# A change to a kernel

A Trainium2 kernel in Tile. Each change is traced through the code before it is run; then its result is given, and at the end why.

## The inputs

From the reference program:

~~~python
D_MODEL = 1024
BATCH = 1
SEQ = 512
DEPTH = 2
HEAD_DIM = 128
N_MEM_TOK = 256
MEM_HEADS = 4
MEM_W = MEM_HEADS * HEAD_DIM
A_GROUPS = ((128, 1), (512, 4), (2048, 16))
N_A_GROUPS = len(A_GROUPS)
A_HEADS = 8
A_W = A_HEADS * HEAD_DIM
B_Q_HEADS = 8
B_KV_HEADS = 2
B_GROUP = B_Q_HEADS // B_KV_HEADS
B_W = B_Q_HEADS * HEAD_DIM
B_KV_W = B_KV_HEADS * HEAD_DIM
MIX_W = A_W
BRANCH_W = MIX_W + MEM_W
IN_A = 3 * N_A_GROUPS * A_W + MEM_W + BRANCH_W
IN_B = B_W + 2 * B_KV_W + MEM_W + BRANCH_W
ROPE_THETA = 500000.0
ROT_DIM_A = HEAD_DIM // 4
AXIAL_THETA = 10000.0
GRID_W = 64
Q_BLOCK = 128
EPS = 1e-6
N_A = (DEPTH + 1) // 2
N_B = DEPTH // 2
kernel_name = 'hybrid_dilated_axial_gqa_encoder'
_drawn_inputs = setup_inputs
def setup_inputs(seed: int = 0) -> dict:
    key = jax.random.key(seed)
    ks = jax.random.split(key, 16)
    nrm = jax.random.normal
    f32 = jnp.float32
    return {
        'x': nrm(ks[0], (BATCH, SEQ, D_MODEL), f32),
        'mem': nrm(ks[1], (BATCH, N_MEM_TOK, D_MODEL), f32),
        'norm_g': 1.0 + 0.01 * nrm(ks[2], (DEPTH, D_MODEL), f32),
        'mem_norm_g': 1.0 + 0.01 * nrm(ks[3], (DEPTH, D_MODEL), f32),
        'w_mem_kv': nrm(ks[4], (DEPTH, D_MODEL, 2 * MEM_W), f32) * D_MODEL ** -0.5,
        'mem_qn_g': 1.0 + 0.01 * nrm(ks[5], (DEPTH, HEAD_DIM), f32),
        'mem_kn_g': 1.0 + 0.01 * nrm(ks[6], (DEPTH, HEAD_DIM), f32),
        'w_out': nrm(ks[7], (DEPTH, BRANCH_W, D_MODEL), f32) * BRANCH_W ** -0.5,
        'w_in_a': nrm(ks[8], (N_A, D_MODEL, IN_A), f32) * D_MODEL ** -0.5,
        'qn_a': 1.0 + 0.01 * nrm(ks[9], (N_A, N_A_GROUPS, HEAD_DIM), f32),
        'kn_a': 1.0 + 0.01 * nrm(ks[10], (N_A, N_A_GROUPS, HEAD_DIM), f32),
        'w_in_b': nrm(ks[11], (N_B, D_MODEL, IN_B), f32) * D_MODEL ** -0.5,
        'qn_b': 1.0 + 0.01 * nrm(ks[12], (N_B, HEAD_DIM), f32),
        'kn_b': 1.0 + 0.01 * nrm(ks[13], (N_B, HEAD_DIM), f32),
    }
def setup_inputs(seed=0):
    import zlib
    import numpy as np
    out = dict(_drawn_inputs(seed))
    spreads = {}
    factors = {'norm_g': 8.0,
     'mem_norm_g': 8.0,
     'mem_qn_g': 8.0,
     'mem_kn_g': 8.0,
     'qn_a': 8.0,
     'kn_a': 8.0,
     'qn_b': 8.0,
     'kn_b': 8.0}
    for name, (base, spread) in spreads.items():
        noise = np.random.default_rng([zlib.crc32(name.encode()), seed]).standard_normal(out[name].shape)
        drawn = base * np.exp(spread * noise) if base else spread * noise
        out[name] = __import__('jax').numpy.asarray(drawn.astype(out[name].dtype))
    for name, factor in factors.items():
        out[name] = (out[name] * factor).astype(out[name].dtype)
    return out
~~~

## The kernel

This version passes the check below. Parts that the changes do not touch are left out, as marked.

~~~python
import math
from contextlib import ExitStack
import numpy as np
import concourse.bass as bass
import concourse.tile as tile
from concourse import mybir
from concourse._compat import with_exitstack
F32 = mybir.dt.float32
F32R = mybir.dt.float32r
AF = mybir.ActivationFunctionType
ALU = mybir.AluOpType
AX = mybir.AxisListType
PSUM = bass.MemoryType.PSUM
DRAM = bass.MemoryType.DRAM
D, S, NM = 1024, 512, 256
EPS = 1e-6
QS = 128 ** -0.5
# ... lines 18 to 24 stand in the diff
LO_K, LO_V = (0, 5), (0, 3)
PD = 2
EO = 2, 2, 1, 2, 2, 1
YB = {"m": (2, 2), "k": (1, 1, 1), 0: (1, 2, 1), 1: (1, 2, 1)}
Y = [3, 2, 2, 2, 3, 2, 2, 1, 1, 1]
A_ORDER = "01234567mab"
PLAN = ["W2"] + ["T2"] * 2 + ["W1", "W2s"] + ["W2" if c.isdigit() else "W1" for c in A_ORDER[1:]] + ["W2"] + ["O1"] * 2 + ["T2b"] * 2 + ["W1bs"] + ["W1b"] * 6 + ["W2b"] + ["O1"] * 2
SEQ = [1, 2, 0] + list(range(3, len(PLAN)))
T4_AT = {4: 4}
T1_DMA = 17
KEEP = {"T2": 8, "T2b": 6, "O1": 6, "W1": 9, "W2": 10, "W2s": 9, "W1bs": 9, "W1b": 7, "W2b": 9}
class Driver:
    def __init__(self):
# ... lines 38 to 40 left out
        self.after = []
        self.first = []
        self.banks = []
    def release(self, gen, delay):
        self.banks.append([self.slot + delay, gen])
    def free(self):
        due = [t for t in self.banks if t[0] <= self.slot + 1]
        self.banks = [t for t in self.banks if t[0] > self.slot + 1]
        for _, gen in due:
            try:
                self.urgent.append([self.slot + 1 + max(1, next(gen)), gen])
            except StopIteration:
                pass
    def spawn(self, gen, delay=0):
        self.urgent.append([self.slot + delay, gen])
    def later(self, gen, delay=0):
        self.bulk.append([self.slot + delay, gen])
    def late(self, f):
        self.after.append(f)
    def soon(self, f):
        self.first.append(f)
    def _begin(self):
        first, self.first = self.first, []
        for f in first:
# ... lines 65 to 70 left out
    def tick(self, bulk=None):
# ... lines 72 to 76 left out
        n = bulk or BULK
        for t in self.bulk[:ACTIVE]:
# ... lines 79 to 83 left out
        self.after = []
# ... lines 85 to 91 left out
        self.after = []
    def drain(self):
        while self.urgent or self.bulk or self.first or self.banks:
            self.free()
            self.tick(ACTIVE)
@with_exitstack
def trunk_kernel(ctx: ExitStack, tc: tile.TileContext, x, mem, wall, norm_g, mem_norm_g, gcol,
                 qn_a, kn_a, qn_b, kn_b, ident_d, mask_d, tab_a, tab_b, out):
    nc = tc.nc
    V, A, G, T = nc.vector, nc.scalar, nc.gpsimd, nc.tensor
    pool = ctx.enter_context(tc.tile_pool(name="pool", bufs=1))
    small = ctx.enter_context(tc.tile_pool(name="small", bufs=8))
# ... lines 104 to 109 left out
    def m4(dt=F32, name="m4"):
        return pool.tile([128, 1024], dt, tag="m4", name=name, bufs=NM4)
    def s2(dt=F32, name="s2"):
        return pool.tile([128, 512], dt, tag="s2", name=name, bufs=NS2)
    def pj(name="pj"):
        return psum.tile([128, 512], F32, tag="pj", name=name, bufs=4)
    def at(name="at"):
        return psum.tile([128, 512], F32, tag="at", name=name, bufs=4)
    def sm(n, name):
        return small.tile([128, n], F32, tag="sm%d" % n, name=name)
    def split(hi, lo, src, act=True):
        if act:
            A.copy(hi, src)
        else:
            V.tensor_copy(hi, src)
        V.tensor_tensor(lo, src, hi.bitcast(F32), ALU.subtract)
    def mm3(o, lh, ll, rh, rl, start, stop):
        T.matmul(o, lh, rh, start=start, stop=False, skip_group_check=True)
        T.matmul(o, lh, rl, start=False, stop=False, skip_group_check=True)
        T.matmul(o, ll, rh, start=False, stop=stop, skip_group_check=True)
    def mm_early(o, a, b, c, d, start):
        T.matmul(o, a, b, start=start, stop=False, skip_group_check=True)
        T.matmul(o, c, d, start=False, stop=False, skip_group_check=True)
    def mm_late(o, a, b, stop):
        T.matmul(o, a, b, start=False, stop=stop, skip_group_check=True)
    ORDER = ("21", "11", "T1", "T2", "22", "T3", "T4")
    LOADS = (("21", "21"), ("11", "11"), ("T1", "12"), ("T2", "22"), ("22", "22"), ("T3", "12"))
    GROUPS = {"T2": (2, 2), "T2b": (2, 2), "O1": (1, 4)}
    def pieces(kind):
        return 2 * GROUPS[kind][0] if kind in GROUPS else 4 if kind in ("W1", "W1b", "W1bs") else 8
    class Weights:
        def __init__(self):
# ... lines 142 to 144 left out
            for c in SEQ:
                kind, d = PLAN[c], sum(pieces(k) for k in PLAN[:c])
                base = len(self.items)
                if kind in GROUPS:
                    units, nb = GROUPS[kind]
                    if kind == "O1":
                        n = PLAN[c - 1] == "O1"
                        for x in range(2):
                            self.items.append((c, "P", x))
                            self.last.append(g + 5)
                            self.allocs.append(((c, "P", x), d + x, kind))
# ... lines 156 to 158 left out
                        units = 0
                    for u in range(units):
                        for x in (2 * u, 2 * u + 1):
                            self.items.append((c, "P", x))
                            self.last.append(g + (u + 1) * nb - 1)
                            self.allocs.append(((c, "P", x), d, kind))
                            self.users[c, "P", x] = 1
                            d += 1
                        self.need += [base + 2 * u + 2] * nb
                    g += units * nb
                else:
                    n = 1 if kind in ("W1", "W1b", "W1bs") else 2
                    at = {k: d + i * n for i, k in enumerate(("21", "11", "12", "22"))}
                    self.allocs += [((c, k, x), at[q] + x, kind) for k, q in LOADS for x in range(n)]
                    for k in ORDER:
                        for x in range(n):
                            self.items.append((c, k, x))
                            self.last.append(g)
                            self.need.append(len(self.items))
                            if k[0] == "T":
                                self.sums.append(((c, k, x), at["11" if k == "T1" else "22"] + x))
# ... lines 180 to 186 left out
            self.tile, self.load_at, self.at, self.lo_at = {}, {}, {}, {}
# ... lines 188 to 195 left out
        def dma(self, most=9):
            while self.allocs and self.live < KEEP[self.allocs[0][2]] and most:
                most -= 1
                key, d, _ = self.allocs.pop(0)
                self.live += 1
                self.tile[key] = m4(name="wl")
                self.load_at[key] = self.g
                if key[1][0] != "T":
                    self.at[key] = self.g
                nc.sync.dma_start(self.tile[key], wall[d])
        def ripe(self, at, key, force, n=None):
            return key in at and (force or self.g - at[key] >= (LEAD if n is None else n))
        def sum(self, force=False, want=None):
            for n, (key, d) in enumerate(self.sums[:8]):
# ... lines 210 to 212 left out
                if k == "T1" and c >= T1_DMA:
                    if not self.ripe(self.load_at, key, force):
                        continue
                    G.dma_start(self.tile[key], wall[d], accum_op=ALU.add)
                elif k == "T1":
                    if not (self.ripe(self.load_at, key, force) and self.ripe(self.at, (c, "11", x), force)):
                        continue
                    V.tensor_tensor(self.tile[key], self.tile[key], self.tile[c, "11", x], ALU.add)
                    self.use((c, "11", x))
                elif k == "T2":
                    if not (self.ripe(self.load_at, key, force) and self.ripe(self.at, (c, "T1", x), force, 1 if c < T1_DMA else None)):
                        continue
                    G.dma_start(self.tile[key], self.tile[c, "T1", x], accum_op=ALU.add)
                    self.use((c, "T1", x))
                elif k == "T3":
                    if not self.ripe(self.load_at, key, force):
                        continue
                    G.dma_start(self.tile[key], wall[d], accum_op=ALU.add)
                else:
                    if not (self.ripe(self.lo_at, (c, "21", x), force, 1) and self.ripe(self.at, (c, "T2", x), force, T4_AT.get(c))):
                        continue
                    self.tile[key] = self.tile[c, "21", x]
                    G.dma_start(self.tile[key], self.tile[c, "T2", x], accum_op=ALU.add)
                    self.use((c, "T2", x))
                self.at[key] = self.g
# ... lines 238 to 240 left out
        def hi(self, force=False):
            i = self.n_hi
            if i >= len(self.items) or not self.ripe(self.at, self.items[i], force, 1 if self.items[i][1] == "T1" and self.items[i][0] < T1_DMA else None):
                return False
            if i >= RING and self.last[i - RING] > self.g - (not force and self.items[i - RING][1] != "P"):
                return False
            self.n_hi += 1
            wh = pool.tile([128, 1024], F32R, tag="wh", name="wh", bufs=RING)
            wo = pool.tile([128, 1024], F32R, tag="wo", name="wo", bufs=RING)
            A.copy(wh, self.tile[self.items[i]])
            self.hi_at.append(self.g)
            self.op.append((wh, wo))
            return True
        def lo(self):
            i = self.n_lo
            self.n_lo += 1
            wh, wo = self.op[i]
            key = self.items[i]
            V.tensor_tensor(wo, self.tile[key], wh.bitcast(F32), ALU.subtract)
            self.lo_at[key] = self.g
            self.use(key)
        def ready(self, n):
            while self.n_lo < n:
                if self.n_hi == self.n_lo:
                    key = self.items[self.n_hi]
                    if key not in self.at:
                        self.dma()
                    while key not in self.at:
                        assert self.sum(True, key) or self.sum(True), (self.g, key)
                    assert self.hi(True), (self.g, key)
                self.lo()
        def advance(self):
            self.g += 1
            for _ in range(1 if self.kinds[self.g] == "W1bs" else 2):
                if self.n_lo < self.n_hi and self.hi_at[self.n_lo] < self.g:
                    self.lo()
            self.sum()
            if self.hi():
                self.hi()
            self.dma()
            if self.g + 1 < len(self.need):
                self.ready(self.need[self.g + 1])
        def take(self):
            assert self.n_lo > self.taken, (self.g, self.taken)
# ... lines 285 to 291 stand in the diff
            for h, l in (W.take(), W.take()):
                w += [(h[:, k * 512:(k + 1) * 512], l[:, k * 512:(k + 1) * 512]) for k in range(2)]
# ... lines 294 to 301 stand in the diff
                    drv.release(evac(b, ps[b]), 2)
                W.advance()
                drv.tick()
    n_half = [0]
    PRODUCTS = (("12", 0, True), ("11", 1, True), ("S1", 0, True), ("S2", 1, False), ("S4", 0, False), ("S3", 1, False), ("22", 0, True))
    def s_chunk(n, act, ev, tokens=True, pre=None, half=False, soon=False, tight=False, place=None):
        units, per = n // 256, 1024 // n
        bank, snap = [None, None], {}
        def keep(name, u, b):
            t = snap[name, u] = place({"z": "11", "s5": "22", "s2": "12", "s3": "21"}[name], u) if place else s2(name="sn")
            A.copy(t, b)
# ... lines 313 to 317 left out
        def diff(u):
            if (u, "22") not in snap:
                c = snap[u, "22"] = snap["s5", u]
                V.tensor_tensor(c, c, snap["s3", u], ALU.subtract)
        def add(q, name, u, b):
# ... lines 323 to 325 left out
            V.tensor_tensor(t, b, t, ALU.subtract if q == "12" else ALU.add)
            yield 1
            yield from ev(q, u, t)
        after = ((keep, "z"), (add, "11", "z"), (keep, "s5"), (keep, "s2"), (add, "12", "s2"), (keep, "s3"), (add, "21", "s3"))
        for i, (a, s, fresh) in enumerate(PRODUCTS):
            while a not in act:
                drv.tick()
            if fresh:
                bank[s] = [pj() for _ in range(units)]
            for x in range(units):
                wh, wo = [t.rearrange("p (k c) -> p k c", c=n) for t in W.take()]
                ah, al = act[a][:, 0], act[a][:, 1]
                def regions():
                    for b in range(2):
                        o = bank[s][b] if units == 2 else bank[s][0][:, b * 256:(b + 1) * 256]
                        for k in range(per):
                            yield b, k, x * per + k, slice(b * 128, (b + 1) * 128), o
                for b, k, kk, bs, o in regions():
# ... lines 344 to 347 left out
                    st = fresh and kk == 0 and (units == 2 or b == 0)
# ... lines 349 to 358 left out
                W.advance()
                if x == units - 1:
                    f, *arg = after[i]
                    for u in range(units):
                        d = 2 if f is keep or tight and i == 1 else 2 + u + (units == 1 and i == 6 and not soon)
                        drv.release(f(*arg, u, bank[s][u]), d)
                drv.tick()
    def rstd_of(ss, n):
        r = sm(n, "rstd")
        e = sm(n, "mse")
        G.tensor_scalar(e, ss, EPS, None, ALU.add)
        G.tensor_tensor(r, e, half[:, 0:n], ALU.pow)
        return r
    ident = pool.tile([128, 128], F32, name="ident")
    gc = pool.tile([128, 10], F32, name="gc")
    gk = pool.tile([128, 3], F32, name="gk")
    tabs = pool.tile([128, 2048], F32, tag="tabs", name="tabs", bufs=1)
# ... lines 376 to 382 stand in the diff
    A.activation(small.tile([128, 1], F32, tag="sm1", name="warm"), half[:, 0:1], AF.Exp)
    class Act:
        def __init__(self, n):
            per = 1024 // n
            self.tiles = [[m4(F32R, "act").rearrange("p (k t) -> p k t", k=per) for _ in range(8 // per)] for _ in range(2)]
            self.part = [[t[:, k] for t in ts for k in range(per)] for ts in self.tiles]
            self.per = per
        def block(self, part, j, cs):
            return self.tiles[part][4 * j // self.per][:, 4 * j % self.per:4 * j % self.per + 4, cs]
    def norm_1(xb, both=False):
        ss = sm(2, "ss")
        for j in range(2):
            jk = s2(name="sq")
            if both and j:
                V.tensor_tensor_reduce(jk, xb[j], xb[j], 1.0 / 1024.0, 0.0, ALU.mult, ALU.add, ss[:, j:j + 1])
            else:
                A.activation(jk, xb[j], AF.Square, scale=1.0 / 32.0, accum_out=ss[:, j:j + 1])
        r, e = sm(1, "rstd"), sm(1, "mse")
        G.tensor_tensor(e, ss[:, 0:1], ss[:, 1:2], ALU.add)
        return rstd_of(e, 1)
    def norm_2(xb, r, row, js=(0, 1)):
        for j in js:
            V.scalar_tensor_tensor(xb[j], xb[j], r, row[j], ALU.mult, ALU.mult)
    def turn4(src, hi, lo, mid=None):
        p = at("xT")
        for k in range(4):
            T.transpose(p[:, k * 128:(k + 1) * 128], src[:, k * 128:(k + 1) * 128], ident)
        p = p.rearrange("p (k t) -> p k t", k=4)
        if mid:
            mid()
        if hi is not None:
            split(hi, lo, p)
        return p
    def norm_3(xb, dst, c0, j):
        cs = slice(c0, c0 + 128)
        turn4(xb[j], dst.block(0, j, cs), dst.block(1, j, cs))
# ... lines 419 to 433 stand in the diff
        full[k, c] = s2(name="f" + k).rearrange("p (k t) -> p k t", k=4)
        return full[k, c]
    def slot(H, k, c):
        if c == 0:
            part[k] = big(F32R, "h" + k).rearrange("p (a k t) -> p a k t", a=2, k=4)
        else:
            H[k] = part[k]
        cs = slice(c * 128, (c + 1) * 128)
        return part[k][:, 0, :, cs], part[k][:, 1, :, cs]
    def first_t(H, top, c):
        ps = [(k, turn4(top[j], *slot(H, k, c))) for k, j in (("12", 1), ("11", 0))]
        for k, p in ps:
            A.copy(whole(k, c), p)
    def diffs_t(H, low, c):
        f22 = whole("22", c)
        A.copy(f22, turn4(low[1], None, None))
        p = turn4(low[0], None, None)
        yield 1
        s1, s3 = whole("S1", c), whole("S3", c)
        V.tensor_tensor(s1, p, f22, ALU.subtract)
        V.tensor_tensor(s3, full["11", c], p, ALU.subtract)
        split(*slot(H, "S1", c), s1)
    def rest_t(H, c, ds, spread=False):
        def put(k, f):
            hi, lo = slot(H, k, c)
            A.copy(hi, f)
            drv.late(lambda: V.tensor_tensor(lo, f, hi.bitcast(F32), ALU.subtract))
        s1, s2_, s4, s3, f22 = [full.pop((k, c)) for k in ("S1", "11", "12", "S3", "22")]
        V.tensor_tensor(s2_, s1, s2_, ALU.subtract)
        if not spread:
            V.tensor_tensor(s4, s4, s2_, ALU.add)
        put("S2", s2_)
        if spread:
            yield ds[0] - 1
            V.tensor_tensor(s4, s4, s2_, ALU.add)
            yield 1
        else:
            yield ds[0]
        put("S4", s4)
        yield ds[1]
        put("S3", s3)
# ... lines 475 to 485 stand in the diff
        V.tensor_tensor(xn[:, 0:n], p.rearrange("p (a b) -> p a b", a=4)[:, 0:n],
                        r[:, 0:n, None].to_broadcast([128, n, 128]), ALU.mult)
        return xn
    def transpose4(xn, n=4):
        p = at("qT")
        for j in range(n):
            T.transpose(p[:, j * 128:(j + 1) * 128], xn[:, j, :], ident)
        return p.rearrange("p (a b) -> p a b", a=4)
    gq_m = [gc[:, 6 + i:7 + i] for i in range(2)]
    gk_m = [gc[:, 8 + i:9 + i] for i in range(2)]
    def halves(t):
        return [t[:, 0:512], t[:, 512:1024]]
    def row_load(name, src):
# ... lines 499 to 510 stand in the diff
        t = [m4(name="m") for _ in range(2)]
        for b in range(2):
            nc.sync.dma_start(t[b], mem[b * 128:(b + 1) * 128])
        t = [halves(v) for v in t]
        yield MEM_D
        norm_2(t[0], rm[:, 0:1], rows["m"])
        yield 1
        norm_2(t[1], rm[:, 1:2], rows["m"])
        M = Act(NM)
        for b in range(2):
            for j in range(2):
                norm_3(t[b], M, b * 128, j)
            yield 1
        Ms[layer] = M
    def put_norm(q, gain, hi, lo, wait=0):
        drv.late(lambda: A.activation(hi, q, AF.Copy, scale=gain))
        if wait:
# ... lines 528 to 539 stand in the diff
                cs = slice(b * 128, (b + 1) * 128)
                yield from put_norm(q, gk_m[layer], kt_[0][:, :, cs], kt_[1][:, :, cs], LO_K[layer])
# ... lines 542 to 553 stand in the diff
        last = max(k for k, _, _ in stages)
        for t in range(n + last):
            while ready and t < n and not ready(t):
                yield 1
            for k, f, late in stages:
                if 0 <= t - k < n:
                    if late:
                        drv.late(lambda f=f, i=t - k: f(i))
                    else:
                        f(t - k)
            yield step
    def mem_attn(qm, km, vm, put, step):
        sc, pr, pts, tp, oo = {}, {}, {}, {}, {}
        def score(i):
            h, b2 = divmod(i, 2)
            sp = sc[i] = at("sm").rearrange("p (b k) -> p b k", b=2)
            for j in range(2):
                cs = slice((2 * b2 + j) * 128, (2 * b2 + j + 1) * 128)
                mm3(sp[:, j, :], qm[h // 2][0][:, h % 2, cs], qm[h // 2][1][:, h % 2, cs], km[0][:, h, :], km[1][:, h, :], True, True)
        def top(i):
            pr[i] = (sm(2, "nmm"), sm(2, "denm"), sm(2, "rdm"), s2(name="pm").rearrange("p (b k) -> p b k", b=2))
            V.tensor_reduce(pr[i][0], sc[i], axis=AX.X, op=ALU.max, negate=True)
        def exps(i):
            nm, den, rd, pp = pr[i]
            sp = sc.pop(i)
            for j in range(2):
                A.activation(pp[:, j], sp[:, j], AF.Exp, bias=nm[:, j:j + 1], accum_out=den[:, j:j + 1])
        def recip(i):
            V.reciprocal(pr[i][2], pr[i][1])
        def scale(i):
            _, _, rd, pp = pr[i]
            for j in range(2):
                A.activation(pp[:, j], pp[:, j], AF.Copy, scale=rd[:, j:j + 1])
        def turn(i):
            pp = pr.pop(i)[3]
            pt2 = m4(F32R, "pmT").rearrange("p (a k q) -> p a k q", a=2, k=2)
            pts[i] = [pt2[:, 0], pt2[:, 1]]
            pt = tp[i] = at("pmt").rearrange("p (k q) -> p k q", k=2)
            for k in range(2):
                for j in range(2):
                    T.transpose(pt[:, k, j * 128:(j + 1) * 128], pp[:, j, k * 128:(k + 1) * 128], ident)
        def hi(i):
            A.copy(pts[i][0], tp[i])
        def lo(i):
            V.tensor_tensor(pts[i][1], tp.pop(i), pts[i][0].bitcast(F32), ALU.subtract)
        def pv(i):
            h, b2 = divmod(i, 2)
            p = pts.pop(i)
            if b2 == 0:
                oo[h] = at("om")
            o, hs = oo[h][:, b2 * 256:b2 * 256 + 256], slice(h * 128, (h + 1) * 128)
# ... lines 605 to 608 left out
        def out_(i):
            h, b2 = divmod(i, 2)
            if b2:
                os = put(h)
                A.copy(os, oo.pop(h))
                put(h, os)
        yield from pipeline(8, (0, score, 0), (4, pv, 0), (3, turn, 0), (2, scale, 0), (1, exps, 0),
                            (0, top, 1), (1, recip, 1), (3, hi, 1), (3, lo, 1), (4, out_, 1), step=step)
    def out_rest(ys, acc, done, evac):
        def ev(n, b, p):
            while (n, b) not in done:
                yield 1
            V.tensor_tensor(acc[b][n], p, acc[b][n], ALU.add)
            yield 1
            yield from evac(n, b, acc[b])
        ws = []
        for bs in ((0, 1), (2, 3)):
            for n in range(2):
                if len(ws) == n:
                    ws.append([])
                    for h, l in (W.take(), W.take()):
                        ws[n] += [(h[:, k * 512:(k + 1) * 512], l[:, k * 512:(k + 1) * 512]) for k in range(2)]
                w = ws[n]
                for b in bs:
                    cs = slice(b * 128, (b + 1) * 128)
                    while any(y is None for y in ys):
                        drv.tick()
                    p = pj()
                    for k in range(4):
                        mm_early(p, ys[k][0][:, cs], w[k][0], ys[k][0][:, cs], w[k][1], k == 0)
                    for k in range(4):
                        mm_late(p, ys[k][1][:, cs], w[k][0], k == 3)
                    drv.free()
                    drv.release(ev(n, b, p), 2)
                    W.advance()
                    drv.tick()
    def gates(od, o_done, o_here, direct):
        ys, yf, y_done, YW = [None] * 4, [None, None], set(), {}
        def gate(H, first, g, half=False):
            yt = [[m4(F32R, "y").rearrange("p (h t) -> p h t", h=2) for _ in range(2)] for _ in range(2)] if g == 2 else None
            if g < 2:
                yf[g] = [m4(name="yf") for _ in range(2)]
            def ev(q, u, t):
                i, j = int(q[0]) - 1, int(q[1]) - 1
                h0, ts = first + 2 * j, slice(i * 256, (i + 1) * 256)
                hs, got = (h0, h0 + 1), {}
                tv = t.rearrange("p (h t) -> p h t", h=2)
                def load():
                    if "o" not in got and all(h in o_done for h in hs):
                        o = got["o"] = s2(name="og")
                        nc.sync.dma_start(o.rearrange("p (h t) -> p h t", h=2), od[h0:h0 + 2, :, ts].rearrange("h p t -> p h t"))
                        got[h0] = got[h0 + 1] = o.rearrange("p (h t) -> p h t", h=2)
                    for n, h in enumerate(hs):
                        if h in got:
                            continue
                        if h in o_here:
                            got[h] = o_here[h][:, None, ts].to_broadcast([128, 2, 256])
                        elif h in o_done and (hs[1 - n] in direct):
                            o = s2(name="og")[:, 0:256]
                            nc.sync.dma_start(o, od[h, :, ts])
                            got[h] = o[:, None, :].to_broadcast([128, 2, 256])
                def times(dst):
                    if "o" in got:
                        V.tensor_tensor(dst, t, got["o"], ALU.mult)
                    else:
                        dv = dst.rearrange("p (h t) -> p h t", h=2)
                        for n, h in enumerate(hs):
                            V.tensor_tensor(dv[:, n], tv[:, n], got[h][:, n], ALU.mult)
                load()
                th = s2(name="th")
                A.activation(th, t, AF.Tanh, scale=0.5)
                yield 1
                V.scalar_tensor_tensor(t, th, 1.0, t, ALU.add, ALU.mult)
# ... lines 682 to 689 left out
                if g < 2:
                    times(yf[g][j][:, i * 512:(i + 1) * 512])
                    y_done.add((g, i, j))
                    return
                times(t)
                yield 1
                A.copy(yt[j][0][:, :, ts], tv)
                yield 1
                V.tensor_tensor(yt[j][1][:, :, ts], tv, yt[j][0][:, :, ts].bitcast(F32), ALU.subtract)
                y_done.add((g, i, j))
# ... lines 700 to 703 left out
        def prep_y():
# ... lines 705 to 707 left out
            def put(k, src):
                t = big(F32R, "y" + k)
                for j in range(2):
                    js = slice(j * 512, (j + 1) * 512)
                    lo = t[:, 1024 + j * 512:1024 + (j + 1) * 512]
                    A.copy(t[:, js], src[j])
                    V.tensor_tensor(lo, src[j], t[:, js].bitcast(F32), ALU.subtract)
# ... lines 715 to 725 left out
            s1 = [s2(name="ys") for _ in range(2)]
            for j in range(2):
                V.tensor_tensor(s1[j], a21[j], a22[j], ALU.subtract)
# ... lines 729 to 731 left out
            for j in range(2):
                V.tensor_tensor(s1[j], s1[j], a11[j], ALU.subtract)
# ... lines 734 to 736 left out
            for j in range(2):
                V.tensor_tensor(a12[j], a12[j], s1[j], ALU.add)
# ... lines 739 to 741 left out
            for j in range(2):
                V.tensor_tensor(a21[j], a11[j], a21[j], ALU.subtract)
# ... lines 744 to 748 left out
    def out_proj(YW, ys, src, evac, tiles, half=False):
        acc, done = {}, set()
        def place(q, u):
            i = int(q[0]) - 1
            if 2 * i not in acc:
                for v, t in enumerate(tiles()):
                    acc[2 * i + v] = halves(t)
            return acc[2 * i + u][int(q[1]) - 1]
        def ev(q, u, t):
            b, n = 2 * (int(q[0]) - 1) + u, int(q[1]) - 1
            G.dma_start(t, src[b][:, n * 512:(n + 1) * 512], accum_op=ALU.add)
            yield 2
            done.add((n, b))
        s_chunk(512, YW, ev, half=half, tight=True, place=place)
        out_rest(ys, acc, done, evac)
    xv = x.rearrange("(p c) d -> c p d", c=4)
# ... lines 765 to 787 stand in the diff
    def prep():
        n = {}
        for c in range(5):
            if c < 4:
                n[c] = norm_1(xb[c])
            if c:
                norm_2(xb[c - 1], n[c - 1], rows["x"])
            if 1 < c < 4:
                first_t(H, xb[c - 2], c - 2)
# ... lines 797 to 801 left out
    def setup():
        nc.sync.dma_start(mask, mask_d)
        nc.sync.dma_start(tabA, tab_a.rearrange("p (b c d) -> p b c d", b=2, c=4))
        nc.sync.dma_start(grA[:, 0:3], qn_a[0:1, :, 0:32].to_broadcast([128, 3, 32]))
        nc.sync.dma_start(grA[:, 3:6], kn_a[0:1, :, 0:32].to_broadcast([128, 3, 32]))
        yield 4
        V.tensor_tensor(gk, gc[:, 0:3], gc[:, 3:6], ALU.mult)
        V.tensor_scalar(gk, gk, QS, None, ALU.mult)
        V.tensor_scalar(gc[:, 6:8], gc[:, 6:8], QS, None, ALU.mult)
        V.memset(gk[0:32, :], 1.0)
        V.tensor_scalar(grA[:, 0:3], grA[:, 0:3], QS, None, ALU.mult)
        yield 1
        for cs_ in range(2):
# ... lines 815 to 849 stand in the diff
    v0w = v0d.rearrange("(p c) d -> c p d", c=4)
    def ev_v0(q, u, t):
        i, j = int(q[0]) - 1, int(q[1]) - 1
        nc.sync.dma_start(v0w[2 * i + u][:, j * 512:(j + 1) * 512], t)
        yield 1
    km, vm = mem_kv(0, M, ahead)
    s_chunk(512, H, ev_v0, tight=True)
    od = dram.tile([12, 128, S], F32, name="od", bufs=1)
    o_done, o_here = set(), {}
    def put_od(i, t=None):
        if t is None:
            return s2(name="o")
# ... lines 862 to 865 left out
        o_done.add(i)
    qm = [[m4(F32R, "qm").rearrange("p (h t) -> p h t", h=2) for _ in range(2)] for _ in range(2)]
    seen = [0]
    def ev_qm(q, u, t):
        i, j = int(q[0]) - 1, int(q[1]) - 1
        r = head_sq(t)
# ... lines 872 to 874 left out
        p = at("qT")
        for n in range(4):
            T.transpose(p[:, n * 128:(n + 1) * 128], t[:, (n % 2 * 2 + n // 2) * 128:(n % 2 * 2 + n // 2 + 1) * 128], ident)
        p = p.rearrange("p (h t) -> p h t", h=2)
        hi, lo = [v[:, :, i * 256:(i + 1) * 256] for v in qm[j]]
        yield from put_norm(p, gq_m[0], hi, lo)
# ... lines 881 to 885 left out
        yield from mem_attn(qm, km, vm, lambda h, t=None: put_od(8 + h, t), MEM_STEP[0])
    drv.later(mem_a())
    def head_chunk(h):
        qk0 = m4(name="qk0").rearrange("p (a t) -> p a t", a=2)
        qs = m4(name="qs").rearrange("p (a t) -> p a t", a=2)
        ks = m4(name="ks").rearrange("p (a t) -> p a t", a=2)
        v12 = m4(name="v12").rearrange("p (b a e) -> p b a e", b=4, a=2)
        n_done = [0]
        def ev(q, u, t):
# ... lines 895 to 897 left out
            r = head_sq(t, n)
            if j:
                A.copy(v12[:, b], t[:, 256:512].rearrange("p (a e) -> p a e", a=2))
# ... lines 901 to 904 left out
            G.tensor_tensor(ta[:, 0:n], xn[:, 0:n, 0:32], ropeA[:, 0, b, s0:s0 + n], ALU.mult)
            G.tensor_tensor(tb_[:, 0:n], xn[:, 0:n, 0:32], ropeA[:, 1, b, s0:s0 + n], ALU.mult)
            yield Y[1]
            V.tensor_tensor(xn[:, 0:n, 0:16], ta[:, 0:n, 0:16], tb_[:, 0:n, 16:32], ALU.subtract)
            V.tensor_tensor(xn[:, 0:n, 16:32], ta[:, 0:n, 16:32], tb_[:, 0:n, 0:16], ALU.add)
            yield Y[2]
            p = transpose4(xn, n)
            cs = slice(b * 128, (b + 1) * 128)
            def put():
                if j:
                    A.activation(ks[:, 0, cs], p[:, 0], AF.Copy, scale=gk[:, 1:2])
                    V.tensor_scalar(ks[:, 1, cs], p[:, 1], gk[:, 2:3], None, ALU.mult)
                else:
                    A.copy(qs[:, :, cs], p[:, 1:3])
                    A.copy(qk0[:, 0].rearrange("p (a c) -> p c a", c=4)[:, b], p[:, 0])
                    V.tensor_scalar(qk0[:, 1].rearrange("p (a c) -> p c a", c=4)[:, b], p[:, 3], gk[:, 0:1], None, ALU.mult)
# ... lines 921 to 925 left out
    def attn_a(h, qk0, qs, ks, v12, n_done):
# ... lines 927 to 929 left out
        prob = [m4(name="p").rearrange("p (b k) -> p b k", b=4) for _ in range(2)]
        todo = []
        def exps():
            for o, b, c0, c1 in todo:
                A.activation(prob[o][:, b, c0:c1], prob[o][:, b, c0:c1], AF.Exp, bias=st[:, o, 0, b:b + 1],
                             scale=-1.0, accum_out=st[:, o, 1, b:b + 1])
            todo.clear()
        G.memset(prob[0][:, 0, 0:64], 0.0)
        G.memset(prob[0][:, 3, 192:256], 0.0)
        for o in range(2):
            new = []
            for b2 in range(2):
                sp = at("sa").rearrange("p (b k) -> p b k", b=2)
                mine = []
                for i in range(2):
                    b = 2 * b2 + i
                    cs = slice(b * 128, (b + 1) * 128)
                    if o == 0:
                        lo, hi = max(0, 128 * b - 64), min(S, 128 * b + 192)
                        c0 = lo - (128 * b - 64)
                        c1 = c0 + hi - lo
                        T.matmul(sp[:, i, c0:c1], qk0[:, 0, cs], qk0[:, 1, lo:hi], start=True, stop=True, skip_group_check=True)
                    else:
                        c0, c1 = 0, 256
                        for gg in range(2):
                            T.matmul(sp[:, i, gg * 128:(gg + 1) * 128], qs[:, gg, cs], ks[:, gg, cs],
                                     start=True, stop=True, skip_group_check=True)
                    mine.append((o, b, c0, c1))
                def top(mine=mine, sp=sp):
                    for i, (o, b, c0, c1) in enumerate(mine):
                        V.tensor_tensor_reduce(prob[o][:, b, c0:c1], sp[:, i, c0:c1], mask[:, o * 256 + c0:o * 256 + c1],
                                               -1.0, MB, ALU.add, ALU.min, st[:, o, 0, b:b + 1])
# ... lines 962 to 969 left out
        def load_v0():
            v0 = s2(name="v0").rearrange("p (b e) -> p b e", b=4)
            hs = slice(h * 128, (h + 1) * 128)
# ... lines 973 to 991 left out
        nm = sm(8, "nmM")
        V.tensor_tensor(nm, own[:, :, 0], oth_[:, :, 0], ALU.min)
        d = small.tile([128, 2, 8], F32, tag="d", name="d", bufs=2)
        V.tensor_tensor(d[:, 0], nm, own[:, :, 0], ALU.subtract)
        V.tensor_tensor(d[:, 1], nm, oth_[:, :, 0], ALU.subtract)
        e = small.tile([128, 2, 8], F32, tag="e", name="e", bufs=2)
        drv.soon(lambda: A.activation(e, d, AF.Exp))
# ... lines 999 to 1001 left out
        V.tensor_tensor(w[:, 0], e[:, 0], own[:, :, 1], ALU.mult)
        V.tensor_tensor(w[:, 1], e[:, 1], oth_[:, :, 1], ALU.mult)
        dn = sm(8, "dn")
# ... lines 1005 to 1014 left out
        def scale(o):
# ... lines 1016 to 1022 left out
        def turn(o):
# ... lines 1024 to 1029 left out
            for i, part in enumerate(parts):
# ... lines 1031 to 1033 left out
                def copy(pt=pt, i=i):
                    if o:
                        (V.tensor_copy if i else A.copy)(pts[o][:, i], pt)
                    else:
                        js = slice(i * 512, (i + 1) * 512)
                        split(pts[0][0][:, js], pts[0][1][:, js], pt)
# ... lines 1040 to 1044 left out
        def pv(o):
            oo = at("oo")
            if o:
                for b in range(4):
                    cs = slice(b * 128, (b + 1) * 128)
# ... lines 1050 to 1139 left out
    def ev_qmb(q, u, t):
# ... lines 1141 to 1146 left out
        hi, lo = [v[:, :, i * 256:(i + 1) * 256] for v in qm_b[j]]
# ... lines 1148 to 1153 left out
        yield from mem_attn(qm_b, km, vm, lambda h, t=None: put_ob(8 + h, t), MEM_STEP[1])
# ... lines 1155 to 1178 left out
    def ev_kv(q, u, t):
        i, j = int(q[0]) - 1, int(q[1]) - 1
        if j:
            hi, lo = [v[:, 2 * i:2 * i + 2] for v in vb]
# ... lines 1183 to 1191 left out
    def attn_b():
        sc, pr, pts, tp, rs, oo = {}, {}, {}, {}, {}, {}
        def score(i):
            h, b = divmod(i, 4)
            qh, ql = qs_b[h // 4]
            cs = slice(b * 128, (b + 1) * 128)
# ... lines 1198 to 1207 left out
        def scale(i):
            _, _, rd, pp = pr[i]
# ... lines 1210 to 1218 left out
        def hi(i):
            b2, j = divmod(i, 2)
            A.copy(pts[b2][0][:, :, j * 128:(j + 1) * 128], tp[i])
        def lo(i):
            b2, j = divmod(i, 2)
            qs = slice(j * 128, (j + 1) * 128)
            V.tensor_tensor(pts[b2][1][:, :, qs], tp.pop(i), pts[b2][0][:, :, qs].bitcast(F32), ALU.subtract)
# ... lines 1226 to 1324 left out
    return np.eye(128, dtype=np.float32), mask, tab_a, tab_b
# ... lines 1326 to 1337 left out
def kernel(**inputs):
# ... lines 1339 to 1342 left out
    for name, a in _arrays(inputs).items():
        a = np.ascontiguousarray(a)
        arrays[f"in_{name}_dram"] = a
        args.append(nc.dram_tensor(f"in_{name}_dram", a.shape, mybir.dt.from_np(a.dtype), kind="ExternalInput").ap())
    args.append(nc.dram_tensor("out_0_dram", (S, D), F32, kind="ExternalOutput").ap())
# ... lines 1348 to 1351 left out
~~~

## The check

Each version is built for the chip and then run in the instruction-level simulator with its race detector on. The run must end, and the outputs must be finite and agree with the reference within bounds. A version can fail by a data race, a semaphore race, a deadlock, NaN or inf, wrong values, a read of memory that it has not written, or a refusal by the build. The simulator fills memory that was never written with NaN and refuses most reads of bytes that still belong to an earlier tile. Tile gives a tile its slot at its first write; tiles of one tag take their slots in the order in which the code first writes them, while other ready work may be reordered; a deadlock over slots is found when the kernel is built.

## Change 1, to the kernel above

~~~diff
--- before.py
+++ after.py
@@ -18,7 +18,7 @@
 TCKW = {}
 NBIG, NM4, NS2, SCRATCH = 7, 23, 14, 2048
 RING, LEAD = 4, 2
-BULK, ACTIVE, SET_AT, WARM, MEM_B, PREP_Y, PREP_B, HALF, SET_B = 2, 2, 15, 1, 14, 1, 1, {"a": 3, "b": 3, "o": 0}, 9
+BULK, ACTIVE, SET_AT, IDLE, MEM_B, PREP_Y, PREP_B, HALF, SET_B = 2, 2, 15, (2, 1, 1), 14, 1, 1, {"a": 3, "b": 3, "o": 0}, 9
 MEM_STEP = 1, 1
 MEM_D = 4
 DIRECT, DIRECT_B = (7,), (4, 5, 6, 7)
@@ -285,7 +285,7 @@
             self.taken += 1
             return self.op[self.taken - 1]
     W = Weights()
-    def chunk(units, nb, group, evac, pre=None):
+    def chunk(units, nb, group, evac):
         ps = [None] * nb
         for u in range(units):
             w = []
@@ -294,8 +294,6 @@
             for b in range(nb):
                 if u == 0:
                     ps[b] = pj()
-                if pre:
-                    pre(u, b)
                 group(w, u, b, ps[b])
                 drv.free()
                 if u == units - 1:
@@ -376,7 +374,7 @@
     mask = tabs[:, 0:512]
     ropeA = tabs[:, 512:2048].rearrange("p (c b s e) -> p c b s e", c=2, b=4, s=6)
     half = pool.tile([128, 8], F32, name="half")
-    rm = pool.tile([128, 2], F32, name="rm")
+    rm = pool.tile([128, 6], F32, name="rm")
     ones = tabs[0:1, 0:128]
     V.memset(half, -0.5)
     V.memset(ones, 1.0)
@@ -419,15 +417,17 @@
     def nat(b):
         return lambda act, p, k: act.part[p][k][:, b * 128:(b + 1) * 128]
     NAT = [nat(b) for b in range(4)]
-    def proj_t(act, sels, evac, pre=None):
+    def proj_t(act, sels, evac, mid=None):
         def group(w, u, b, p):
             for k in range(4):
                 kk = 4 * u + k
                 mm_early(p, sels[b](act, 0, kk), w[k][0], sels[b](act, 1, kk), w[k][0], kk == 0)
+            if mid:
+                mid(u, b)
             for k in range(4):
                 kk = 4 * u + k
                 mm_late(p, sels[b](act, 0, kk), w[k][1], kk == 7)
-        chunk(2, len(sels), group, evac, pre)
+        chunk(2, len(sels), group, evac)
     part = {}
     full = {}
     def whole(k, c):
@@ -475,11 +475,11 @@
         yield ds[2]
         put("22", f22)
         yield 1
-    def head_sq(p, n=4):
+    def head_sq(p, n=4, by=QS):
         ss = sm(n, "hss")
         for j in range(n):
             jk = small.tile([128, 128], F32, tag="junk", name="junk", bufs=2)
-            A.activation(jk, p[:, j * 128:(j + 1) * 128], AF.Square, scale=QS, accum_out=ss[:, j:j + 1])
+            A.activation(jk, p[:, j * 128:(j + 1) * 128], AF.Square, scale=by, accum_out=ss[:, j:j + 1])
         return rstd_of(ss, n)
     def head_mul(p, r, n=4, dst=None):
         xn = (s2(name="xn") if dst is None else dst).rearrange("p (a b) -> p a b", a=4)
@@ -499,12 +499,6 @@
         t = m4(name="row")
         nc.sync.dma_start(t, src.to_broadcast([128, D]))
         rows[name] = halves(t)
-    def row_bank(name, times=1, bank=at):
-        r = [bank("row") for _ in range(2)]
-        for j in (1, 0):
-            for _ in range(times):
-                T.matmul(r[j], ones, rows[name][j][0:1, :], start=True, stop=True)
-        return r
     Ms = {}
     def mem_norm(layer):
         row_load("m", mem_norm_g[layer:layer + 1, :])
@@ -528,12 +522,14 @@
             yield wait
         drv.soon(lambda: V.scalar_tensor_tensor(lo, q, gain, hi.bitcast(F32), ALU.mult, ALU.subtract))
         yield 1
-    def mem_kv(layer, M, pre=None):
+    def mem_kv(layer, M, mid=None):
         kt_ = [m4(F32R, "kmT").rearrange("p (h t) -> p h t", h=4) for _ in range(2)]
         vt_ = [m4(F32R, "vm").rearrange("p (b e) -> p b e", b=2) for _ in range(2)]
         def ev_k(b, p):
-            r = head_sq(p)
+            r = head_sq(p) if layer else head_sq(p, by=rm[:, 2 + b:3 + b])
             def rest():
+                if not layer:
+                    G.tensor_scalar(r, r, rm[:, b:b + 1], None, ALU.mult)
                 xn = head_mul(p, r)
                 yield 2
                 q = transpose4(xn)
@@ -542,12 +538,13 @@
             drv.release(rest(), 2)
             yield 1
         def ev_v(b, p):
-            A.activation(vt_[0][:, b], p, AF.Copy, scale=0.5)
+            h = 0.5 if layer else rm[:, 4 + b:5 + b]
+            A.activation(vt_[0][:, b], p, AF.Copy, scale=h)
             if b and LO_V[layer]:
                 yield LO_V[layer]
-            V.scalar_tensor_tensor(vt_[1][:, b], p, 0.5, vt_[0][:, b].bitcast(F32), ALU.mult, ALU.subtract)
-            yield 1
-        proj_t(M, NAT[:2], ev_k, pre)
+            V.scalar_tensor_tensor(vt_[1][:, b], p, h, vt_[0][:, b].bitcast(F32), ALU.mult, ALU.subtract)
+            yield 1
+        proj_t(M, NAT[:2], ev_k, mid)
         proj_t(M, NAT[:2], ev_v)
         return kt_, vt_
     def pipeline(n, *stages, ready=None, step=1):
@@ -765,23 +762,25 @@
     xt = [m4(name="x") for _ in range(4)]
     rows = {}
     mt = [m4(name="m") for _ in range(2)]
+    row0 = m4(name="row0")[0:1, 0:512]
+    nc.scalar.dma_start(row0, mem_norm_g[0:1, 0:512])
     nc.scalar.dma_start(ident, ident_d)
-    row0 = m4(name="row0")[0:1, :]
-    nc.sync.dma_start(row0, mem_norm_g[0:1, :])
-    rows["m0"] = halves(row0)
-    row1 = m4(name="row1")[0:1, :]
-    nc.sync.dma_start(row1, norm_g[0:1, :])
-    rows["x0"] = halves(row1)
+    row1 = s2(name="row1")
+    nc.sync.dma_start(mt[0][:, 0:512], mem[0:128, 0:512])
+    W.dma(2)
+    nc.sync.dma_start(mt[1][:, 0:512], mem[128:256, 0:512])
+    nc.sync.dma_start(row1, mem_norm_g[0:1, 512:1024].to_broadcast([128, 512]))
     for b in range(2):
-        nc.sync.dma_start(mt[b], mem[b * 128:(b + 1) * 128])
-        W.dma(1)
+        nc.sync.dma_start(mt[b][:, 512:1024], mem[b * 128:(b + 1) * 128, 512:1024])
+    W.dma(2)
+    row_load("x", norm_g[0:1, :])
     W.dma(2)
     tabA = s2(name="tabA")[:, 0:256].rearrange("p (b c d) -> p b c d", b=2, c=4)
     grA = s2(name="grA")[:, 0:192].rearrange("p (s c) -> p s c", s=6)
     nc.sync.dma_start(gc, gcol)
     for c in range(4):
         nc.sync.dma_start(xt[c], xv[c])
-        if c % 2:
+        if c % 2 and c < 3:
             W.dma(2)
     H, H2 = {}, {}
     xb = [halves(t) for t in xt]
@@ -815,35 +814,55 @@
             G.tensor_tensor(ropeA[:, cs_], tabA[:, cs_, :, None, :].to_broadcast([128, 4, 6, 32]),
                             grA[:, None].to_broadcast([128, 4, 6, 32]), ALU.mult)
             yield 1
-    first = row_bank("m0", WARM)
-    gain = row_bank("x0", 1, pj)
-    rows["x"] = halves(m4(name="row"))
-    def busy(n):
-        T.matmul(at("busy")[:, 0:n], ones, rows["m0"][0][0:1, 0:n], start=True, stop=True)
+    z = s2(F32R, "z")
+    V.memset(z.bitcast(F32), 0.0)
+    def idle(n):
+        for _ in range(n):
+            T.matmul(at("idle"), z[:, 0:128], z, start=True, stop=True)
+    idle(IDLE[0])
+    row = at("row")
+    T.matmul(row, ones, row0, start=True, stop=True)
     mb, M = [halves(t) for t in mt], Act(NM)
-    nst = [norm_1(mb[0], True)]
+    ss = [sm(2, "ss") for _ in range(2)]
+    mg = {}
+    def times(b, j):
+        t = mg[b, j] = s2(name="mg")
+        V.tensor_tensor(t, mb[b][j], row1 if j else row, ALU.mult)
+    def square(b, j):
+        A.activation(s2(name="sq"), mb[b][j], AF.Square, scale=1.0 / 32.0, accum_out=ss[b][:, j:j + 1])
+    def factor(b):
+        e = sm(1, "mse")
+        G.tensor_tensor(e, ss[b][:, 0:1], ss[b][:, 1:2], ALU.add)
+        r = rstd_of(e, 1)
+        for k, by in enumerate((1.0, QS, 0.5)):
+            G.tensor_scalar(rm[:, 2 * k + b:2 * k + b + 1], r, by, None, ALU.mult)
+    def place_m(b, j, act=True, p=None):
+        cs = slice(b * 128, (b + 1) * 128)
+        split(M.block(0, j, cs), M.block(1, j, cs), p or turn4(mg[b, j], None, None), act)
+    square(0, 0)
+    times(0, 0)
+    idle(IDLE[1])
+    p = turn4(mg[0, 0], None, None)
+    idle(IDLE[2])
     W.hi(True)
-    norm_2(mb[0], nst[0], first, (0,))
-    def mid():
-        busy(128)
-        W.lo()
-        nst.append(norm_1(mb[1]))
-    turn4(mb[0][0], M.block(0, 0, slice(0, 128)), M.block(1, 0, slice(0, 128)), mid)
+    place_m(0, 0, False, p)
     W.hi(True)
-    norm_2(mb[1], nst[1], first, (0,))
     W.lo()
+    times(1, 0)
+    W.lo()
+    for b, j in ((1, 0), (0, 1), (1, 1)):
+        square(b, j)
+    for b in range(2):
+        times(b, 1)
+        factor(b)
     def ahead(u, b):
+        if (u, b) == (0, 0):
+            place_m(1, 0)
+            W.hi(True)
+            W.hi(True)
         if (u, b) == (0, 1):
-            for j in range(2):
-                A.copy(rows["x"][j], gain[j])
-            norm_3(mb[1], M, 128, 0)
-            for c in range(2):
-                G.tensor_copy(rm[:, c:c + 1], nst[c])
-            for c in range(2):
-                norm_2(mb[c], nst[c], first, (1,))
-        if (u, b) == (1, 0):
-            for c in range(2):
-                norm_3(mb[c], M, 128 * c, 1)
+            place_m(0, 1)
+            place_m(1, 1)
     drv.spawn(prep(), PD)
     drv.spawn(setup(), SET_AT)
     v0d = dram.tile([S, D], F32, name="v0d", bufs=1)
~~~

### Trace

1. Hunks in order.
 - Constants: `WARM` goes and `IDLE = (2, 1, 1)` comes.
 - `chunk` loses `pre`. `proj_t` gains `mid`, called between `mm_early` and `mm_late`.
 - `rm` grows from 2 to 6 columns.
 - `head_sq` gets `by`. `row_bank` is removed.
 - `mem_kv` in layer 0 scales by columns of `rm` in `ev_k`, `rest` and `ev_v`.
 - Loads: `row0` is a half row in tag m4, `row1` a broadcast half row in s2. `mt` comes in halves, `rows["x"]` by `row_load`, and the `W.dma` calls are moved.
 - Start: `z` (s2, F32R), `idle` banks and `row` in tag `at`, `mg` and `sq` in s2, `ss`, `factor`, `place_m`, and a new `ahead`.

2. Removed names. The printed uses of `row_bank`, `busy`, `first`, `gain`, `nst` and `WARM` all go with the hunks. `chunk(2, len(sels), group, evac)` matches the new signature. `mem_kv(0, M, ahead)` fills `mid` by position. `s_chunk` keeps its own `pre`. Other callers are left out and are not judged. Closed on the printed lines.

3. Does the deferred norm give the same K and V? Before, M held m·r·g. Now `times` forms m·g only, so the projection p lacks the factor r of each token.
 - Tokens are the partitions of p in `ev_k`, so a [128,1] column is the right shape.
 - `factor(b)` writes `rm[:, 2 * k + b:2 * k + b + 1]`. For b=0: columns 0 (r), 2 (r·QS), 4 (r·0.5). For b=1: columns 1, 3, 5.
 - `head_sq(p, by=rm[:, 2 + b:3 + b])` squares p·r·QS, whose sum is the mean of the normalised k squared, with EPS added after as before.
 - `G.tensor_scalar(r, r, rm[:, b:b + 1], None, ALU.mult)` then makes p·r·rstd in `head_mul`.
 - `ev_v` uses `rm[:, 4 + b:5 + b]` for both the hi copy and the lo subtraction, so lo is the residue of that hi.
 The values agree. Layer 1 reads `rm[:, 0:1]` and `rm[:, 1:2]` in `mem_norm`, still plain r.

4. Who writes `rm` before the first read? `square(0, 0)`, then the loop over (1,0), (0,1), (1,1), fill four `ss` columns. `factor(0)` and `factor(1)` are issued before `mem_kv`. All six columns are written. The scale 1/32 squared gives 1/1024 per element, so the two halves sum to the mean. `rstd_of(e, 1)` raises it to -0.5. These GpSimd operands are all in SBUF.

5. Gains. `ones` [1,128] is memset by `V.memset(ones, 1.0)`; `row0` is [1,512] by DMA. `T.matmul(row, ones, row0, ...)` writes [128,512] fp32, exactly one bank. `times(b, 0)` reads `row`, its one PSUM input, beside SBUF `mb[b][0]`; the Trainium skill's PSUM page allows VectorE one PSUM tensor input. `times(b, 1)` uses `row1`, holding gain columns 512 to 1023 on all 128 partitions. Both halves have the right gains. The later mask DMA over `tabs` comes after the read of `ones` in code order, and Tile orders that write after read.

6. Are `mt` and `xt` fully loaded? `mt[0][:, 0:512]`, `mt[1][:, 0:512]`, then both `[:, 512:1024]`. `halves` reads those ranges. All four `xt[c]` are loaded. `rows["x"]` is broadcast to 128 partitions and `prep` reads it by halves. No unwritten range is read.

7. M blocks against the matmuls. For n=256, `per` = 4, so `block(part, j, cs)` is all four slices of tile j.
 - Group (0,0) reads b=0, kk 0..3, i.e. j=0: written by `place_m(0, 0, False, p)`.
 - Its mid writes (1,0) by `place_m(1, 0)`; group (0,1) reads b=1, j=0.
 - The mid of (0,1) writes (0,1) and (1,1); groups (1,0) and (1,1) read kk 4..7, j=1.
 Does the mid touch anything that `mm_late` of its own group needs? `mm_late` of (0,0) reads block b=0, j=0, already there. The order holds, and the V projection reads M complete.

8. Transposes inside an open group. `p` of the group is in tag `pj`, `turn4` writes tag `at`. The Trainium skill's PSUM page says a `first_mm` clears only its own bank and quadrants, and two live tiles never share a bank. The partial sum survives.

9. Slots of `at` (4). First writes: idle, idle, row, xT or idle in order: two idles, `row`, one idle, xT(0,0), one idle, then xT(1,0), xT(0,1), xT(1,1). The fifth takes the place of an idle that nobody reads. `row` must last until `times(1, 0)`, issued before `mem_kv`; xT(0,0) ends at its split. No cycle: each release rests on earlier code.

10. Slots of s2 (14). Early tiles: `row1`, `z`, four `mg`, four `sq` without readers, so ten even if none were released. `tabA` and `grA` are first written in `setup`, at delay 15; `mg` and `row1` have had their last readers by the mid of (0,1), while `prep` is spawned with delay 2. It fits.

11. Slots of m4 (23). DMA'd before compute: `row0` 1, `mt` 2, weights 2+2+2+2 = 8, the x row 1, `xt` 4, total 16. M adds 4, making 20. `kt_` and `vt_` add 4 for 24, yet `row0` ends at its matmul and `mt` at the last `times` and `square`, all earlier in code, so 21. The count of early weights was 1+1+2+2+2 = 8 before also, against `KEEP["T2"]` of 8. No deadlock.

12. Weight ring. Before `mem_kv`: hi, hi, lo, lo, giving n_hi = n_lo = 2, and group u=0 takes two. The mid of (0,0) calls `W.hi(True)` twice for items 2 and 3, both below RING = 4, with tiles loaded as they are among the first eight. `advance` then runs `lo` for both if `hi_at < g`; `ready` would do it otherwise. Two more `take` at u=1 find four. A starting value of `self.g` is left out, but g only rises after the mid, so `hi_at` is older. Closed.

13. Do the four idle matmuls read defined data? `V.memset(z.bitcast(F32), 0.0)` fills all 512 columns before `idle(IDLE[0])`, and stationary `z[:, 0:128]` and moving `z` are both F32R. The result is never read. Would the build want an F32R operand produced by an F32R-typed write? Other F32R operands printed are written as F32R; the Trainium skill does not say such a rule, so this remains an open risk rather than a finding.

14. `p or turn4(...)` tests an access pattern for truth. With p given, it is either that object or, if its class defined a false truth value, a repeated transpose of the same `mg[0, 0]` with the same result. A class that refused the test would stop the build; nothing printed shows one.

15. Pointer operands. `scale=by` and `scale=h` are [128,1] fp32 columns, a form the Trainium skill's ScalarE page gives for ACTIVATE. `scalar_tensor_tensor` takes `h` as a pointer scalar, with p its one PSUM tensor. All start at partition 0, so quadrants agree.

16. Weighing. No certain fault was met. The riskiest new read is that of M by group (0,1), closed by `place_m(1, 0)` in the mid of (0,0); the scaling by `rm` is closed by `factor(b)` before `mem_kv`. What stays open is the build's view of the F32R `z` and of `p or`. The forecast is that the version passes.

Verdict before the run: it passes the check (chance of passing: 80 in 100).

### Result

The version passed the check. It also gave the right result on a Trainium2 chip.

## Why change 1 passed

A near version was refused by the build:

~~~text
AssertionError: memset: ap has dtype dt.float32r, which MEMSET cannot write (the compiler back end fails NEFF generation with NCC_IXCG864, an ISA check); memset a float32 bitcast of the access pattern instead, ap.bitcast(dt.float32), which fills it with the constant's float32 bits (a float32r matmul truncates the low 12 mantissa bits of whatever the tile holds)
  line 1370, in kernel: trunk_kernel(tc, *args)
  line 818, in trunk_kernel: V.memset(z, 0.0)
~~~

From that version to this one:

~~~diff
--- before.py
+++ after.py
@@ -816,5 +816,5 @@
             yield 1
     z = s2(F32R, "z")
-    V.memset(z, 0.0)
+    V.memset(z.bitcast(F32), 0.0)
     def idle(n):
         for _ in range(n):
@@ -861,8 +861,6 @@
             W.hi(True)
             W.hi(True)
-            W.lo()
         if (u, b) == (0, 1):
             place_m(0, 1)
-            W.lo()
             place_m(1, 1)
     drv.spawn(prep(), PD)
~~~

The place that could most easily have broken is the new filler operand `z = s2(F32R, "z")`. It is the only added tile that is both typed F32R and filled by a memset, and the build has a rule for that. The passing line is `V.memset(z.bitcast(F32), 0.0)`: the instruction writes float32, while `T.matmul(at("idle"), z[:, 0:128], z, start=True, stop=True)` reads the same bytes as F32R.

The near version had `V.memset(z, 0.0)`, and its message names that line: "ap has dtype dt.float32r, which MEMSET cannot write". The rule comes from the message. The message's remark on truncated low mantissa bits is harmless here, since zero has none set and the idle banks are never read.

The numerical risk, moving the token factor r past the projection, holds by the code: `head_sq(p, by=rm[:, 2 + b:3 + b])`, `G.tensor_scalar(r, r, rm[:, b:b + 1], None, ALU.mult)` and `h = 0.5 if layer else rm[:, 4 + b:5 + b]` restore it, and `factor(b)` is issued for both blocks before `mem_kv(0, M, ahead)`.

The near version also had two `W.lo()` calls in `ahead`. The refusal says nothing of them, and their effect was not run.

The trace in hindsight. The forecast was right. Steps 3, 4 and 7 decided it for values and order, and step 13 quoted the bitcast line that matters to the build. Step 13 asked about a producer rule for F32R matmul operands; the result settles that this memset is accepted through the bitcast, and that `p or` in step 14 builds. Step 9 holds: `IDLE` is `(2, 1, 1)` and the order is two idles, `row`, one idle, xT(0,0), one idle, so the sixth tile is the last idle and "The fifth takes the place of an idle" stands; the list itself is right, only its opening "idle, idle, row, xT or idle" is loose, since the fourth is always an idle. Step 12 names the left-out start of `self.g` but does not need it, since `advance` raises `self.g` only after the mid; step 2 leaves unseen callers unjudged.

To carry over. When a change adds a float32r tile filled by a memset, check that the memset writes through a float32 bitcast; when it moves a per-token factor past a projection, check that each consumer of the product applies it once.
